# A change to a kernel

A Trainium2 kernel in Tile for eight cores. Each change is traced through the code before it is run; then its result is given, and at the end why.

## The inputs

From the reference program:

~~~python
D_MODEL = 1024
BATCH = 1
SEQ = 512
DEPTH = 2
CHUNK = 64
N_MEM = 256
SB_HEADS = 8
SB_HEAD_DIM = 64
SB_WIDTH = SB_HEADS * SB_HEAD_DIM
SB_BLOCK = 128
CV_WIDTH = D_MODEL // 2
CV_KERNEL = 31
SC_WIDTH = D_MODEL // 2
SC_KERNEL = 3
N_BRANCH = 3
OFF_SB = 0
OFF_CV = OFF_SB + 3 * SB_WIDTH
OFF_SC = OFF_CV + 2 * CV_WIDTH
OFF_GATE = OFF_SC + 3 * SC_WIDTH
IN_WIDTH = OFF_GATE + N_BRANCH * D_MODEL
XA_HEADS = 4
XA_HEAD_DIM = D_MODEL // XA_HEADS
PEER_HEADS = 8
N_KEYS = 128
N_EXPERTS = N_KEYS * N_KEYS
PEER_KEY_DIM = 128
PEER_TOPK = 16
PEER_BLOCK = 128
kernel_name = "hybrid_sb_conformer_shortconv_peer_block"
_drawn_inputs = setup_float32
def setup_float32(seed: int = 0) -> dict:
    key = jax.random.key(0)
    ks = jax.random.split(key, 24)
    f32 = jnp.float32
    nrm = lambda k, shape, s: jax.random.normal(k, shape, f32) * s
    gain = lambda k, shape: 1.0 + 0.01 * jax.random.normal(k, shape, f32)
    L, D = DEPTH, D_MODEL
    return {
        "x": jax.random.normal(ks[0], (BATCH, SEQ, D), f32),
        "mem": jax.random.normal(ks[1], (BATCH, N_MEM, D), f32),
        "norm_mix_g": gain(ks[2], (L, D)),
        "w_in": nrm(ks[3], (L, D, IN_WIDTH), D ** -0.5),
        "conv_dw_w": nrm(ks[4], (L, CV_KERNEL, CV_WIDTH), CV_KERNEL ** -0.5),
        "conv_dw_b": nrm(ks[5], (L, CV_WIDTH), 0.01),
        "conv_ln_g": gain(ks[6], (L, CV_WIDTH)),
        "conv_ln_b": nrm(ks[7], (L, CV_WIDTH), 0.01),
        "sc_w": nrm(ks[8], (L, SC_KERNEL, SC_WIDTH), SC_KERNEL ** -0.5),
        "w_branch": nrm(ks[9], (L, N_BRANCH, SB_WIDTH, D), SB_WIDTH ** -0.5),
        "b_gate": nrm(ks[10], (L, N_BRANCH * D), 0.01),
        "w_out": nrm(ks[11], (L, D, D), D ** -0.5),
        "norm_xa_g": gain(ks[12], (L, D)),
        "norm_mem_g": gain(ks[13], (L, D)),
        "xa_wq": nrm(ks[14], (L, D, D), D ** -0.5),
        "xa_wkv": nrm(ks[15], (L, D, 2 * D), D ** -0.5),
        "xa_wo": nrm(ks[16], (L, D, D), D ** -0.5),
        "norm_ffn_g": gain(ks[17], (L, D)),
        "peer_wq": nrm(ks[18], (L, D, PEER_HEADS * 2 * PEER_KEY_DIM), D ** -0.5),
        "peer_keys": nrm(ks[19], (L, PEER_HEADS, 2, N_KEYS, PEER_KEY_DIM), PEER_KEY_DIM ** -0.5),
        "peer_u": nrm(ks[20], (L, N_EXPERTS, D), D ** -0.5),
        "peer_v": nrm(ks[21], (L, N_EXPERTS, D), PEER_HEADS ** -0.5),
        "final_g": gain(ks[22], (D,)),
    }
def setup_float32(seed=0):
    import zlib
    import numpy as np
    out = dict(_drawn_inputs(seed))
    spreads = {}
    factors = {'conv_ln_g': 3.082,
     'conv_ln_b': 3.306,
     'b_gate': 3.616,
     'norm_xa_g': 5.547,
     'norm_mem_g': 4.755,
     'final_g': 31.926,
     'norm_ffn_g': 3.615}
    for name, (base, spread) in spreads.items():
        noise = np.random.default_rng([zlib.crc32(name.encode()), seed]).standard_normal(out[name].shape)
        drawn = base * np.exp(spread * noise) if base else spread * noise
        out[name] = __import__('jax').numpy.asarray(drawn.astype(out[name].dtype))
    for name, factor in factors.items():
        out[name] = (out[name] * factor).astype(out[name].dtype)
    return out
def setup_inputs():
    return {k: jnp.asarray(v).astype(jnp.bfloat16) for k, v in setup_float32(0).items()}
~~~

## The kernel

This version passes the check below. Parts that the changes do not touch are left out, as marked.

~~~python
import contextlib
import ml_dtypes
import numpy as np
from concourse import bass, mybir
from concourse.kernels.custom_comms.mesh import (
    tile_mesh_allgather_device,
    tile_mesh_alltoall_device,
    tile_mesh_reducescatter_device,
)
F32 = mybir.dt.float32
BF = mybir.dt.bfloat16
I32 = mybir.dt.int32
FH = mybir.dt.float16
ALU = mybir.AluOpType
AF = mybir.ActivationFunctionType
AX = mybir.AxisListType
RG = [list(range(8))]
T8 = ("core_a", "core_b", "hbm")
DUMP = None
def input_shard_spec():
    return {
        "x": (None, T8, None),
        "conv_dw_w": (None, None, T8),
        "conv_dw_b": (None, T8),
        "sc_w": (None, None, T8),
        "peer_u": (None, T8, None),
        "peer_v": (None, T8, None),
    }
def kernel(tc, ins, outs):
    nc = tc.nc
    V, S, G, PE, SY = nc.vector, nc.scalar, nc.gpsimd, nc.tensor, nc.sync
    es = contextlib.ExitStack()
    with es:
        sb = es.enter_context(tc.tile_pool(name="sb", bufs=1))
        pp = es.enter_context(tc.tile_pool(name="pp", bufs=1, space=bass.MemoryType.PSUM))
        def T(shape, dt, tag, bufs=None):
            return sb.tile(shape, dt, name=tag, tag=tag, bufs=bufs)
        NB = {"ps": 2, "z": 4, "tp": 2}
        def PS(shape=(128, 512), dt=F32, tag="ps", bufs=None):
            return pp.tile(list(shape), dt, name=tag, tag=tag, bufs=NB[tag])
        DEP = mybir.DependencyInfo(mybir.DependencyClass.Sync, mybir.DependencyReason.DATA)
        ORD = mybir.DependencyInfo(mybir.DependencyClass.NoSync, mybir.DependencyReason.DATA)
        flight = []
        gates = []
        def ld(out, in_, depth=3):
            i = SY.dma_start(out=out, in_=in_).ins
            if flight:
                tc.add_manual_dep(i, flight[-1].name, ORD, reason="order")
            if len(flight) >= depth:
                tc.add_manual_dep(i, flight[-depth].name, DEP, reason="pace")
            for g in gates:
                tc.add_manual_dep(i, g.name, DEP, reason="gate")
            gates.clear()
            flight.append(i)
        @contextlib.contextmanager
        def after(*insts):
            with contextlib.ExitStack() as st:
                for i in insts:
                    if i is not None:
                        st.enter_context(tc.issue_after(i.ins))
                yield
        def gate(i):
            gates.append(i.ins)
        def dump(name, ap):
            if DUMP is not None:
                d = nc.dram_tensor("dbg_" + name, list(ap.shape), ap.dtype, kind="ExternalOutput")
                nc.sync.dma_start(out=d[tuple(slice(None) for _ in ap.shape)], in_=ap)
        def bc(ap, shape):
            return ap.to_broadcast(list(shape))
        i128 = np.arange(128)
        lt = (i128[:, None] < i128[None, :]).astype(np.float32)
# ... lines 72 to 90 left out
        xin = T([64, 1024], BF, "f2", 3)
        SY.dma_start(out=xin[:, :], in_=ins["x"][0, :, :])
        cons = T([128, 1032], BF, "cons")
        S.dma_start(out=cons[:, :], in_=cst_d[:, :])
        ident, ntri, nones, mask01, mbias, onesD, onesC, ones2 = (cons[:, 128 * i:128 * i + 128] for i in range(8))
        ones2 = ones2[0:2, :]
        mixrow = T([16, 128], BF, "scb")
        SY.dma_start(out=mixrow[:, :], in_=ins["norm_mix_g"][:, :].rearrange("l (k p) -> (l k) p", p=128))
        identh = T([128, 128], FH, "identh")
        iota_i = T([128, 128], I32, "iota_i")
# ... lines 101 to 104 left out
        MAGIC = float(0x5F1FFFF9)
        RC = 0.703952253
        def add_eps(ps, which):
            PE.matmul(ps, lhsT=ones2, rhs=bc(cons[0:2, 1024 + which:1025 + which], (2, ps.shape[-1])), start=False, stop=True)
        def rsq(out, m):
            y = T([128, 64], F32, "rsy")
            t = T([128, 64], F32, "rst")
            n = out.shape[-1]
            rsq2(out, m, y[:, 0:n], t[:, 0:n])
        def rsq2(out, m, y, t):
            V.tensor_scalar(y.bitcast(I32), m.bitcast(I32), -0.5, MAGIC, ALU.mult, ALU.add)
            V.tensor_tensor(t, y, y, ALU.mult)
            V.scalar_tensor_tensor(t, t, -1.0, m, ALU.mult, ALU.mult)
            V.scalar_tensor_tensor(y, t, 2.38924456, y, ALU.add, ALU.mult)
            V.tensor_tensor(t, y, y, ALU.mult)
            V.scalar_tensor_tensor(t, t, -0.5 * RC ** 3, m, ALU.mult, ALU.mult)
            return V.scalar_tensor_tensor(out, t, 1.5 * RC, y, ALU.add, ALU.mult)
        prow = T([78, 128], BF, "cand")
        r = 0
        prow_at = {}
        for nm, rows in (("norm_xa_g", 16), ("norm_mem_g", 16), ("norm_ffn_g", 16),
                         ("conv_ln_g", 8), ("conv_ln_b", 8), ("b_gate", 6), ("final_g", 8)):
            src = ins[nm]
            if nm == "final_g":
                v = src[:].rearrange("(k p) -> k p", p=128)
# ... lines 130 to 135 left out
        crow = T([70, 64], BF, "ccode")
        G.dma_start(out=crow[0:62, :], in_=ins["conv_dw_w"][:, :, :].rearrange("l k c -> (l k) c"))
        G.dma_start(out=crow[62:68, :], in_=ins["sc_w"][:, :, :].rearrange("l k c -> (l k) c"))
        G.dma_start(out=crow[68:70, :], in_=ins["conv_dw_b"][:, :])
        pid = SY.partition_id()
        r = prow_at["b_gate"]
        for l in range(2):
            SY.dma_start(out=prow[r + 3 * l:r + 3 * l + 3, :],
                         in_=ins["b_gate"][l, :].rearrange("(n c) -> n c", c=1024)[:, bass.ds(pid * 128, 128)])
        def load_wm(l):
            wm = T([128, 8, 512], BF, "wm")
            wsrc = ins["w_in"][l, :, 0:4096].rearrange("(k p) (g c) -> k p g c", p=128, c=512)
            for k in range(8):
                ld(out=wm[:, k, :].rearrange("p (g c) -> p g c", c=64),
                             in_=wsrc[k][:, :, bass.ds(pid * 64, 64)], depth=4)
            return wm
        def load_wg(l):
            wg = T([128, 8, 384], BF, "wg")
            wsrc = ins["w_in"][l, :, 4096:7168].rearrange("(k p) c -> p k c", p=128)
            for n in (2, 1, 0):
                ld(out=wg[:, :, n * 128:n * 128 + 128], in_=wsrc[:, :, bass.ds(pid * 128 + 1024 * n, 128)])
            return wg
        def load_sq(src, tag, parts=4):
            w = T([128, 8, 1024], BF, tag)
            v = src.rearrange("(k p) c -> p k c", p=128)
            st = 8 // parts
            for i in range(parts):
                ld(out=w[:, i * st:(i + 1) * st, :], in_=v[:, i * st:(i + 1) * st, :])
            return w
        def load_rows(dram, l, g, tag):
            t = T([128, 4, 1024], BF, tag)
            v = dram[l, g * 512:(g + 1) * 512, :].rearrange("(a p) d -> p a d", p=128)
            for h in range(2):
                ld(out=t[:, 2 * h:2 * h + 2, :], in_=v[:, 2 * h:2 * h + 2, :])
            return t
        W = {}
        def load_first(l):
            W["wm", l] = load_wm(l)
            W["wg", l] = load_wg(l)
        def load_mix(l):
            wb = ins["w_branch"]
            w01 = T([128, 8, 1024], BF, "R0")
            w2 = T([128, 4, 1024], BF, "R1")
            for n in (2, 1, 0):
                dst = w2[:, :, :] if n == 2 else w01[:, n * 4:n * 4 + 4, :]
                for h in range(2):
                    ld(out=dst[:, 2 * h:2 * h + 2, :],
                       in_=wb[l, n, :, :].rearrange("(a p) d -> p a d", p=128)[:, 2 * h:2 * h + 2, :])
                if n == 1 and l == 0:
                    wkv_load()
                if n == 2 and l == 1:
                    W["wout", l] = load_sq(ins["w_out"][l, :, :], "R2")
            W["wbr", l] = (w01, w2)
            if l == 0:
                W["wout", l] = load_sq(ins["w_out"][l, :, :], "R2")
        def load_xa(l):
            W["wq", l] = load_sq(ins["xa_wq"][l, :, :], "R3")
            W["wo", l] = load_sq(ins["xa_wo"][l, :, :], "R4")
        MEM = {}
        def mem_load():
            mbuf = T([128, 4096], BF, "UT0")
            mraw = mbuf[:, 0:2048].rearrange("p (a d) -> p a d", a=2)
            ld(out=mraw, in_=ins["mem"][0, :, :].rearrange("(a p) d -> p a d", p=128))
            MEM["m"] = (mraw, mbuf[:, 2048:4096].bitcast(F32).rearrange("p (b n) -> p b n", b=4))
        mem_load()
        W["wm", 0] = load_wm(0)
# ... lines 202 to 209 left out
        def params():
            V.tensor_copy(identh[:, :], ident)
            pt = PS([128, 78], BF, "tp")
            PE.transpose(pt[:, :], prow[:, :], ident[0:78, 0:78])
            V.tensor_copy(pcol[:, :], pt[:, :])
            a0 = prow_at["conv_ln_g"]
            V.tensor_scalar(hcol[:, :], pcol[:, a0:a0 + 22], 0.5, None, ALU.mult)
        def conv_params():
            V.tensor_tensor(I2[:, :], ident[:, 0:64], ident[:, 64:128], ALU.add)
            pt = PS([128, 70], BF, "tp")
            for h in range(2):
                PE.transpose(pt[64 * h:64 * h + 64, :], crow[:, :], ident[0:70, 0:70])
            V.tensor_copy(ccol[:, :], pt[:, :])
        def gcol(nm, l):
            if nm == "norm_mix_g":
                return mixg[:, 8 * l:8 * l + 8]
            o = prow_at[nm] + 8 * l
            return pcol[:, o:o + 8]
        def build_diag(l):
            w2 = T([128, 18], F32, "w2")
# ... lines 230 to 237 left out
            V.tensor_tensor(dg[:, :, :], bc(I2[:, :].unsqueeze(1), (128, 18, 64)),
                            bc(w2[:, :].unsqueeze(2), (128, 18, 64)), ALU.mult)
            return dg
        hT = T([128, 8, 64], F32, "hT")
        px = PS([128, 8, 64], BF, "tp")
# ... lines 243 to 251 left out
            V.tensor_tensor(hg[:, :, :], hT[:, :, :], bc(gc.unsqueeze(2), (128, 8, 64)), ALU.mult)
            ms = PS([128, 64])
            for k in range(8):
                PE.matmul(ms[:, :], lhsT=onesD, rhs=sq[:, k, :], start=k == 0, stop=False)
            add_eps(ms[:, :], 0)
            mse = T([128, 64], F32, "mse", 2)
            rsq(mse[:, :], ms[:, :])
            mb = bc(mse[:, :].unsqueeze(1), (128, 8, 64))
            r2 = V.tensor_tensor(out, hg[:, :, :], mb, ALU.mult)
            if lo is not None:
                V.tensor_tensor(hg[:, :, :], hg[:, :, :], mb, ALU.mult)
                V.tensor_tensor(lo, hg[:, :, :], out, ALU.subtract)
            W["rms"] = (r1, r2)
        KVs = T([128, 2, 3, 256], FH, "KVs")
        def wkv_load():
            wkv = T([128, 2, 2, 8, 128], BF, "UV3")
            MEM["w"] = wkv
            wkv_load_l(0)
        def wkv_load_l(l):
            for b in range(2):
                ld(out=MEM["w"][:, l, b, :, :], in_=ins["xa_wkv"][l, :, 1024 * b:1024 * b + 1024]
                   .rearrange("(k p) c -> p k c", p=128)[:, :, bass.ds(pid * 128, 128)])
        def mem_prep():
            mraw, mt = MEM["m"]
            mT = T([128, 8, 256], BF, "UT2")
            mh = T([128, 2, 8, 256], BF, "UT3")
            ml = T([128, 2, 8, 256], BF, "UT1")
            msr = T([128, 4], F32, "msr")
            for a in range(2):
                S.activation(mT[:, 4 * a:4 * a + 4, :].rearrange("p a b -> p (a b)"), mraw[:, a, :], AF.Square,
                             accum_out=msr[:, a:a + 1])
            V.tensor_scalar(msr[:, 0:2], msr[:, 0:2], 1.0 / 1024, 1e-6, ALU.mult, ALU.add)
            rsq(msr[:, 2:4], msr[:, 0:2])
            for kk in range(2):
                pm = PS([128, 4, 256], BF, "tp")
                for j in range(4):
                    for a in range(2):
                        PE.transpose(pm[:, j, a * 128:(a + 1) * 128],
                                     mraw[:, a, (4 * kk + j) * 128:(4 * kk + j + 1) * 128], ident)
                V.tensor_copy(mT[:, 4 * kk:4 * kk + 4, :], pm[:, :, :])
            sq = ml[:, 0, :, :]
            S.activation(sq, mT[:, :, :], AF.Square)
            pr = PS([128, 256], F32, "tp")
            for k in range(8):
                PE.matmul(pr[:, :], lhsT=onesD, rhs=sq[:, k, :], start=k == 0, stop=False)
            add_eps(pr[:, :], 0)
            rsq2(mt[:, 0, :], pr[:, :], mt[:, 1, :], mt[:, 2, :])
            for l in range(2):
                g = gcol("norm_mem_g", l)
                for k in range(8):
                    if l == 0:
                        S.mul(mh[:, l, k, :], mT[:, k, :], g[:, k:k + 1])
                    else:
                        G.tensor_scalar(mh[:, l, k, :], mT[:, k, :], g[:, k:k + 1], None, ALU.mult)
                    if l == 0:
                        V.scalar_tensor_tensor(ml[:, l, k, :], mT[:, k, :], g[:, k:k + 1], mh[:, l, k, :],
                                               ALU.mult, ALU.subtract)
                    else:
                        G.tensor_scalar(mt[:, 3, :], mT[:, k, :], g[:, k:k + 1], None, ALU.mult)
                        G.tensor_tensor(ml[:, l, k, :], mt[:, 3, :], mh[:, l, k, :], ALU.subtract)
            MEM["p"] = (mh, ml, msr, mt)
        def mem_kv(l):
            wkv = MEM["w"]
            mh, ml, msr, mt = MEM["p"]
            pk = PS([128, 256], F32, "tp")
            for k in range(16):
                PE.matmul(pk[:, :], lhsT=wkv[:, l, 0, k % 8, :], rhs=(mh, ml)[k // 8][:, l, k % 8, :],
                          start=k == 0, stop=k == 15)
            pv = PS([128, 2, 128], F32, "tp")
            for mb in range(2):
                for k in range(16):
                    PE.matmul(pv[:, mb, :], lhsT=(mh, ml)[k // 8][:, l, k % 8, mb * 128:(mb + 1) * 128],
                              rhs=wkv[:, l, 1, k % 8, :], start=k == 0, stop=k == 15)
            tk = mt[:, 2 + l, :]
            V.tensor_tensor(tk, pk[:, :], mt[:, 0, :], ALU.mult)
            S.copy(KVs[:, l, 0, :], tk)
            V.tensor_tensor(KVs[:, l, 2, :], tk, KVs[:, l, 0, :], ALU.subtract)
            for mb in range(2):
                V.tensor_scalar(KVs[:, l, 1, mb * 128:(mb + 1) * 128], pv[:, mb, :], msr[:, 2 + mb:3 + mb], None, ALU.mult)
        SITES = ((0, 0, 3), (2, 6, 9))
        T1 = AHEAD = 13
        def mixer(l):
            wm, wg = W["wm", l], W.get(("wg", l))
            xn = T([128, 8, 64], FH, "b1", 3)
            rms(gcol("norm_mix_g", l), xn[:, :, :])
            gate(W["rms"][1])
            if l == 0:
                W["wg", 0] = load_wg(0)
                wg = W["wg", 0]
                load_mix(0)
                wkv_load_l(1)
            else:
                load_u(1)
            X = T([128, 8, 8, 64], FH, "ZA")
            tile_mesh_allgather_device(tc, X[:, :, :, :].rearrange("p s k t -> p s (k t)"),
                                       xn[:, :, :].rearrange("p k t -> p (k t)"), "R p f -> S p R f", replica_groups=RG)
            if l == 0:
                with after(*W["rms"]):
                    params()
                    mem_prep()
            MZ = T([128, 4096], FH, "ZB")
            sp = MZ[:, 0:1280]
            at = MZ[:, 1280:2560]
            qT = MZ[0:64, 2560:3072]
            kT = MZ[0:64, 3072:3584]
            vS = MZ[:, 3584:3840]
            YG = T([128, 4096], FH, "HF")
            Y12 = YG[0:64, 0:1024].rearrange("p (s n t) -> p s n t", s=8, n=2)
            Y0 = YG[0:64, 1024:1536].rearrange("p (s t) -> p s t", s=8)
            Y12r = YG[64:128, 0:1024]
            Y0r = YG[64:128, 1024:1536]
            GT = YG[:, 1536:3072].rearrange("p (n s t) -> p n s t", s=8, n=3)
            def proj(ps, w, lo, hi):
                r = None
                for k in range(8):
                    i = PE.matmul(ps, lhsT=w[:, k, lo:hi], rhs=X[:, :, k, :], start=k == 0, stop=k == 7)
                    r = r or i
                return r
            p_qk = PS()
            first = proj(p_qk[:, :], wm, 0, 128)
            with after(first):
                if l == 0:
                    conv_params()
                dg = build_diag(l)
            S.mul(qT, p_qk[0:64, :], 0.125)
            V.tensor_copy(kT, p_qk[64:128, :])
            zs = []
            for i in range(4):
                z = PS(tag="z")
                PE.matmul(z[:, 128 * i:512], lhsT=kT[:, 128 * i:128 * i + 128], rhs=qT[:, 128 * i:512],
                          start=True, stop=False, skip_group_check=True)
                zs.append(z)
            offs = [0, 512, 896, 1152]
            for i in (3, 2, 1, 0):
                n = 512 - 128 * i
                S.activation(sp[:, offs[i]:offs[i] + n], zs[i][:, 128 * i:512], AF.Softplus)
                V.tensor_tensor(sp[:, offs[i]:offs[i] + 128], sp[:, offs[i]:offs[i] + 128], mask01, ALU.mult)
            p_c = PS()
            proj(p_c[:, :], wm, 192, 320)
            th = T([64, 512], F32, "f2", 3)
            S.activation(th[:, :], p_c[64:128, :], AF.Tanh, scale=0.5)
            ub = YG[:, 3072:3614]
            V.memset(ub[0:64, 0:30], 0.0)
            V.memset(ub[64:128, 0:14], 0.0)
            V.memset(ub[64:128, 526:528], 0.0)
            V.scalar_tensor_tensor(ub[0:64, 30:542], th[:, :], 1.0, p_c[0:64, :], ALU.add, ALU.mult)
            V.tensor_copy(ub[64:128, 14:526], ub[0:64, 30:542])
            p_x = PS([64, 512])
            proj(p_x[:, :], wm, 448, 512)
            xs = T([128, 512], FH, "b1", 3)
            S.copy(xs[64:128, :], p_x[:, :])
            p_b = PS()
            proj(p_b[:, :], wm, 320, 448)
# ... lines 405 to 447 left out
                V.tensor_copy(Yc[64 * h2:64 * h2 + 64, :, 1:3, :], Yv[:, :, h2, :, :])
            uc = Yc[:, :, 1, :]
            p_m = PS([128, 64])
            for a in range(4):
                PE.matmul(p_m[:, :], lhsT=onesC, rhs=uc[:, a, :], start=a == 0, stop=a == 3)
            mean = T([128, 64], F32, "mse", 2)
            V.tensor_copy(mean[:, :], p_m[:, :])
            xc = T([128, 4, 64], F32, "f2", 3)
            V.tensor_tensor(xc[:, :, :], uc, bc(mean[:, :].unsqueeze(1), (128, 4, 64)), ALU.subtract)
            xq = T([128, 4, 64], BF, "b1", 3)
            V.tensor_tensor(xq[:, :, :], xc[:, :, :], xc[:, :, :], ALU.mult)
            p_q = PS([128, 64])
            for a in range(4):
                PE.matmul(p_q[:, :], lhsT=onesC, rhs=xq[:, a, :], start=a == 0, stop=False)
            add_eps(p_q[:, :], 1)
            rs = T([128, 64], F32, "mse", 2)
            rsq(rs[:, :], p_q[:, :])
            V.tensor_tensor(xc[:, :, :], xc[:, :, :], bc(hcol[:, 4 * l:4 * l + 4].unsqueeze(2), (128, 4, 64)), ALU.mult)
            V.tensor_tensor(xc[:, :, :], xc[:, :, :], bc(rs[:, :].unsqueeze(1), (128, 4, 64)), ALU.mult)
            V.tensor_tensor(xc[:, :, :], xc[:, :, :], bc(hcol[:, 8 + 4 * l:12 + 4 * l].unsqueeze(2), (128, 4, 64)), ALU.add)
            tt = T([128, 4, 64], F32, "f2", 3)
            S.activation(tt[:, :, :], xc[:, :, :], AF.Tanh)
            V.scalar_tensor_tensor(uc, tt[:, :, :], 1.0, xc[:, :, :], ALU.add, ALU.mult)
            if l == 1:
                KVt = load_kv(1)
            w01, w2 = W["wbr", l]
            Yw = Y0r.rearrange("p (a two t) -> p a two t", two=2, t=64)
            for h2 in range(2):
                V.tensor_copy(Yc[64 * h2:64 * h2 + 64, :, 0, :], Yw[:, :, h2, :])
            def gate_proj(j):
                p_g = PS()
                proj(p_g[:, :], wg, j * 128, j * 128 + 128)
                return S.activation(GT[:, j, :, :], p_g[:, :].rearrange("p (s t) -> p s t", t=64), AF.Tanh,
                                    bias=hcol[:, 16 + 3 * l + j:17 + 3 * l + j], scale=0.5)
            def branch(n):
                p_p = PS([128, 8, 64], tag="z")
                for d in range(8):
                    for a in range(4):
                        wsl = w01[:, n * 4 + a, d * 128:(d + 1) * 128] if n < 2 else w2[:, a, d * 128:(d + 1) * 128]
                        i = PE.matmul(p_p[:, d, :], lhsT=wsl, rhs=Yc[:, a, n, :], start=a == 0, stop=a == 3)
                return p_p, i
            def merge(n, p_p):
                mm = T([128, 512], F32, "f2", 3)
                W["m%d" % n] = V.scalar_tensor_tensor(mm[:, :], GTr[n][:, :].rearrange("p r t -> p (r t)"), 1.0,
                                       p_p[:, :, :].rearrange("p a b -> p (a b)"), ALU.add, ALU.mult)
                return mm
            def gate_xchg(n):
                tile_mesh_alltoall_device(tc, GTr[n], GT[:, n, :, :], replica_groups=RG)
            GTr = {}
            gate_proj(2)
            gate_proj(1)
            gt = gate_proj(0)
            GTf = T([128, 3, 8, 64], FH, "wg")
            GTr = [GTf[:, n, :, :] for n in range(3)]
            tile_mesh_alltoall_device(tc, GTf[:, 1:3, :, :], GT[:, 1:3, :, :], "R P n S F -> S P n R F", replica_groups=RG)
            gate_xchg(0)
            p2, _ = branch(2)
            p1, _ = branch(1)
            p0, po = branch(0)
            W["gt"], W["po"] = gt, po
            if l == 0:
                with after(gt, po):
                    mem_kv(0)
                KVt = load_kv(0)
            trans_u(l, 0, SITES[l][0], po, gt)
            m2 = merge(2, p2)
            m1 = merge(1, p1)
            V.tensor_tensor(m1[:, :], m1[:, :], m2[:, :], ALU.add)
            m0 = merge(0, p0)
            if l == 0:
                gate(W["m0"])
                load_xa(0)
                load_u(0)
            mg = T([128, 8, 64], FH, "b1", 3)
            for h in range(2):
                cs = slice(256 * h, 256 * h + 256)
                V.tensor_tensor(mg[:, 4 * h:4 * h + 4, :].rearrange("p a b -> p (a b)"), m0[:, cs], m1[:, cs], ALU.add)
            W["pe_mix", l] = dense(W["wout", l], mg, 0.5)
            dump(f"hmix{l}", hT[:, :, :])
            trans_u(l, SITES[l][0], SITES[l][1], W["pe_mix", l])
            return KVt
        def dense(w, act, scale):
            p_h = PS([128, 8, 64])
            for d in range(8):
                for k in range(8):
                    r = PE.matmul(p_h[:, d, :], lhsT=w[:, k, d * 128:(d + 1) * 128], rhs=act[:, k, :], start=k == 0, stop=k == 7)
                if d % 4 == 3:
                    hv = hT[:, d - 3:d + 1, :]
                    V.scalar_tensor_tensor(hv, p_h[:, d - 3:d + 1, :], scale, hv, ALU.mult, ALU.add)
            return r
        def load_kv(l):
            KV = T([128, 8, 2, 256], FH, "ZB")
            KL = T([128, 8, 256], FH, "wm")
            kvo = KV[:, :, :, :].rearrange("p s a b -> p s (a b)")
            with tc.collective(replica_groups=RG, shared_outs=[kvo, KL[:, :, :]], sems=2) as cc:
                cc.remote_dma_broadcast_einops(kvo, KVs[:, l, 0:2, :].rearrange("p a b -> p (a b)"), remote_sem=cc.sems[0],
                                               repeat="R p f -> S p R f")
                cc.remote_dma_broadcast_einops(KL[:, :, :], KVs[:, l, 2, :], remote_sem=cc.sems[1],
                                               repeat="R p f -> S p R f")
                cc.wait_inc(cc.sems[0], 16, acquire=[kvo])
                cc.wait_inc(cc.sems[1], 16, acquire=[KL[:, :, :]])
            return KV, KL
        def xattn(l, KVt):
            KV, KL = KVt
            hn = T([128, 8, 64], FH, "b1", 3)
            hl = T([128, 8, 64], FH, "b1", 3)
            rms(gcol("norm_xa_g", l), hn[:, :, :], hl[:, :, :])
            w = W["wq", l]
            p_q = PS([128, 8, 64])
            for hx in (hn, hl):
                for d in range(8):
                    for k in range(8):
                        PE.matmul(p_q[:, d, :], lhsT=w[:, k, d * 128:(d + 1) * 128], rhs=hx[:, k, :],
                                  start=hx is hn and d == 0 and k == 0, stop=hx is hl and k == 7, skip_group_check=True)
            q = T([128, 8, 64], FH, "b1", 3)
            for h in range(2):
                hs = slice(4 * h, 4 * h + 4)
                V.tensor_scalar(q[:, hs, :], p_q[:, hs, :], 1.0 / 16, None, ALU.mult)
            ql = T([128, 8, 64], FH, "b1", 3)
            for h in range(2):
                hs = slice(4 * h, 4 * h + 4)
                V.scalar_tensor_tensor(ql[:, hs, :], p_q[:, hs, :], 1.0 / 16, q[:, hs, :], ALU.mult, ALU.subtract)
            p_s = PS([128, 2, 256])
            for hp in range(2):
                for hh in range(2):
                    hd = 2 * hp + hh
                    for e in range(6):
                        sc_i = PE.matmul(p_s[64 * hp:64 * hp + 64, hh, :], lhsT=(q, q, ql)[e // 2][:, 2 * hd + e % 2, :],
                                  rhs=KL[:, 2 * hd + e % 2, :] if e // 2 == 1 else KV[:, 2 * hd + e % 2, 0, :],
                                  start=e == 0, stop=e == 5)
            trans_u(l, SITES[l][1], SITES[l][2], sc_i)
            nmx = T([128, 2], F32, "nmx")
            V.reduce_max(nmx[:, :], p_s[:, :, :], axis=AX.X)
            V.tensor_scalar(nmx[:, :], nmx[:, :], -1.0, None, ALU.mult)
            ssum = T([128, 2], F32, "ssum")
            ex = T([128, 2, 256], F32, "f2", 3)
            for hh in range(2):
                S.activation(ex[:, hh, :], p_s[:, hh, :], AF.Exp, bias=nmx[:, hh:hh + 1], accum_out=ssum[:, hh:hh + 1])
            V.reciprocal(ssum[:, :], ssum[:, :])
            a = T([128, 2, 256], FH, "b1", 3)
            for hh in range(2):
                V.tensor_scalar(a[:, hh, :], ex[:, hh, :], ssum[:, hh:hh + 1], None, ALU.mult)
            p_t = PS([128, 4, 128], FH)
            for hh in range(2):
                for mb in range(2):
                    PE.transpose(p_t[:, 2 * hh + mb, :], a[:, hh, mb * 128:(mb + 1) * 128], identh[:, :])
            aT = T([128, 4, 128], FH, "b1", 3)
            V.tensor_copy(aT[:, :, :], p_t[:, :, :])
            p_o = PS([128, 8, 64])
            for hd in range(4):
                hp, hh = hd // 2, hd % 2
                for cb in range(2):
                    for mb in range(2):
                        PE.matmul(p_o[:, 2 * hd + cb, :],
                                  lhsT=KV[:, 2 * hd + cb, 1, mb * 128:mb * 128 + 128],
                                  rhs=aT[:, 2 * hh + mb, 64 * hp:64 * hp + 64], start=mb == 0, stop=mb == 1)
            o = T([128, 8, 64], FH, "b1", 3)
            V.tensor_copy(o[:, :, :], p_o[:, :, :])
            W["pe_xa", l] = dense(W["wo", l], o, 1.0)
            dump(f"hxa{l}", hT[:, :, :])
        def load_u(l):
            W["u", l] = [load_rows(ins["peer_u"], l, g, f"UV{g}") for g in range(4)]
        def load_v(l):
            W["v", l] = [load_rows(ins["peer_v"], l, g, f"UV{g}") for g in range(4)]
        def load_peer(l):
            kk2 = T([128, 2, 16, 128], BF, "R1")
            kraw = kk2[:, 0, :, :]
            wp = ins["peer_wq"][l, :, :].rearrange("(k p) c -> p k c", p=128)
            res = []
            for i, tag in enumerate(("R0", "R2")):
                t = T([128, 8, 1024], BF, tag)
                for j in range(4):
                    ld(out=t[:, 2 * j:2 * j + 2, :], in_=wp[:, 2 * j:2 * j + 2, i * 1024:(i + 1) * 1024])
                res.append(t)
            W["pwq", l] = res
            ld(out=kraw, in_=ins["peer_keys"][l, :, :, :, :].rearrange("h q n c -> n (h q) c"))
            W["kraw", l] = kk2
        def trans_u(l, lo, hi, *behind):
            if lo == hi:
                return
            if lo == 0:
                W["UT", l] = [T([128, 8, 512], BF, f"UT{g}") for g in range(4)]
            UT = W["UT", l]
            with after(*behind):
                for e in range(lo, hi):
                    raw = W["u", l][e // 4]
                    for h in range(2):
                        p_t = PS([128, 4, 128], BF, "tp")
                        for k in range(4):
                            PE.transpose(p_t[:, k, :], raw[:, e % 4, (4 * h + k) * 128:(4 * h + k + 1) * 128], ident)
                        S.copy(UT[e // 4][:, 4 * h:4 * h + 4, (e % 4) * 128:(e % 4 + 1) * 128], p_t[:, :, :])
        def trans_k(l):
            with after(W["pe_xa", l]):
                trans_k_(l)
        def trans_k_(l):
            kT = W["kraw", l][:, 1, :, :]
            for hb in range(2):
                p_t = PS([128, 8, 128], BF, "tp")
                for j in range(8):
                    PE.transpose(p_t[:, j, :], W["kraw", l][:, 0, 8 * hb + j, :], ident)
                S.copy(kT[:, 8 * hb:8 * hb + 8, :], p_t[:, :, :])
            W["kT", l] = kT
        SEGS = ((0, 1, 16, 0), (1, 2, 8, 16), (3, 2, 4, 32), (5, 11, 2, 40))
        NC_ = 62
        def peer(l):
            hn = T([128, 8, 64], FH, "b1", 3)
            rms(gcol("norm_ffn_g", l), hn[:, :, :])
            gate(W["rms"][1])
            load_v(l)
            if l == 0:
                load_xa(1)
            HF = T([128, 8, 8, 64], FH, "HF")
            tile_mesh_allgather_device(tc, HF[:, :, :, :].rearrange("p s k t -> p s (k t)"),
                                       hn[:, :, :].rearrange("p k t -> p (k t)"), "R p f -> S p R f", replica_groups=RG)
            PT = T([128, 4096], FH, "wm")
            q = PT[:, 0:1024].rearrange("p (a t) -> p a t", t=64)
            key = PT[:, 1024:3072].bitcast(F32).rearrange("p (a n) -> p a n", n=128)
            kreg = PT[:, 1024:3072].bitcast(F32)
            sreg = PT[:, 3072:4096].bitcast(F32)
            for b in range(2):
                p_q = PS([128, 8, 64])
                for d in range(8):
                    for k in range(8):
                        PE.matmul(p_q[:, d, :], lhsT=W["pwq", l][b][:, k, d * 128:(d + 1) * 128], rhs=hn[:, k, :],
# ... lines 672 to 700 left out
            for i0, ni, nj, off in SEGS:
                def o(t):
                    return t[:, :, off:off + ni * nj].rearrange("p a (i j) -> p a i j", j=nj)
                def s1(t):
                    return bc(t[:, :, 0, i0:i0 + ni].unsqueeze(3), (128, 4, ni, nj))
                def s2(t):
                    return bc(t[:, :, 1, 0:nj].unsqueeze(2), (128, 4, ni, nj))
                V.tensor_tensor(o(cand), s1(va), s2(va), ALU.add)
                V.tensor_tensor(o(cc), s1(code), s2(code), ALU.bitwise_or)
# ... lines 710 to 738 left out
            dump(f"gb{l}", gb[:, :, :])
            trans_u(l, SITES[l][2], T1, W["pe_xa", l])
            UT = W["UT", l]
            Z = [T([128, 8, 512], FH, "ZA"), T([128, 8, 512], FH, "ZB")]
            def u_tile(e):
                if e + AHEAD < 16 and e + AHEAD >= T1:
                    trans_u(l, e + AHEAD, e + AHEAD + 1)
                p_a = PS(tag="z")
                for k in range(8):
                    PE.matmul(p_a[:, :], lhsT=UT[e // 4][:, k, (e % 4) * 128:(e % 4 + 1) * 128], rhs=HF[:, :, k, :],
                              start=k == 0, stop=k == 7)
                S.activation(Z[e // 8][:, e % 8, :], p_a[:, :], AF.Gelu)
# ... lines 751 to 754 left out
            OH = [T([128, 2, 128, 16], FH, "UT0"), T([128, 2, 128, 16], FH, "UT1")]
            GS = T([128, 4, 2048], FH, "R2")
            GR = T([128, 4, 2048], FH, "R0")
# ... lines 758 to 760 left out
                for j in range(2):
                    V.tensor_tensor(oh[:, j, :, :], iotaE[:, :, :], bc(gb[:, 1 + j, tsl].unsqueeze(1), (128, 128, 16)),
                                    ALU.is_equal)
                V.tensor_tensor(oh[:, 0, :, :], oh[:, 0, :, :], bc(gb[:, 0, tsl].unsqueeze(1), (128, 128, 16)), ALU.mult)
                gsv = GS[:, q4, :].rearrange("p (e t) -> p e t", t=16)
                for t4 in range(4):
                    p_g = PS([128, 4, 128])
                    for j in range(4):
                        t = t4 * 4 + j
                        PE.matmul(p_g[:, j, :], lhsT=oh[:, 1, :, t], rhs=oh[:, 0, :, t], start=True, stop=True)
                    dst = gsv[:, :, t4 * 4:t4 * 4 + 4]
                    src = p_g[:, :, :].rearrange("p t e -> p e t")
                    S.copy(dst, src)
                tile_mesh_alltoall_device(tc, GR[:, q4, :].rearrange("p (s f) -> p s f", s=8),
                                          GS[:, q4, :].rearrange("p (s f) -> p s f", s=8), replica_groups=RG)
                for e in range(8 + 2 * q4, 10 + 2 * q4):
                    u_tile(e)
            for ec in range(2):
                for q4 in range(4):
                    grv = GR[:, q4, :].rearrange("p (s e t) -> p e s t", s=8, t=16)
                    zv = Z[ec][:, :, :].rearrange("p e (s t) -> p e s t", t=64)[:, :, :, 16 * q4:16 * q4 + 16]
                    zm = V.tensor_tensor(zv, zv, grv[:, ec * 8:ec * 8 + 8, :, :], ALU.mult)
            if l == 0:
                load_mix(1)
            YS = T([128, 2, 2048], FH, "UT2")
            yr = T([128, 2, 256], FH, "scb")
            Vt = W["v", l]
            for hf in range(2):
                for db in range(4):
                    p_y = PS([128, 2, 256], tag="ps" if hf and db < 2 else "z")
                    for j in range(2):
                        d = 2 * db + j
                        for e in range(16):
                            zv = Z[e // 8][:, e % 8, :].rearrange("p (s t) -> p s t", t=64)[:, :, 32 * hf:32 * hf + 32]
                            PE.matmul(p_y[:, j, :], lhsT=Vt[e // 4][:, e % 4, d * 128:(d + 1) * 128], rhs=zv,
                                      start=e == 0, stop=e == 15)
                    if hf == 0:
                        dst = YS[:, 0, :].rearrange("p (s d t) -> p s d t", s=8, t=32)[:, :, 2 * db:2 * db + 2, :]
                    else:
                        dst = YS[:, 1, 1024 * (db // 2):1024 * (db // 2) + 1024].rearrange(
                            "p (s d t) -> p s d t", s=8, t=32)[:, :, 2 * (db % 2):2 * (db % 2) + 2, :]
                    src = p_y[:, :, :].rearrange("p d (s t) -> p s d t", t=32)
                    if db % 2:
                        V.tensor_copy(dst, src)
                    else:
                        S.copy(dst, src)
                    if hf == 0 and db < 3 or db % 2 == 0:
                        continue
                    d0, d1 = (0, 8) if hf == 0 else (2 * db - 2, 2 * db + 2)
                    n = 32 * (d1 - d0)
                    tile_mesh_reducescatter_device(
                        tc, yr[:, hf, 32 * d0:32 * d1],
                        YS[:, hf, :].rearrange("p (s f) -> p s f", s=8)[:, :, 32 * d0:32 * d1] if hf == 0 else
                        YS[:, hf, 1024 * (db // 2):1024 * (db // 2) + 1024].rearrange("p (s f) -> p s f", s=8),
                        "R p S f -> S p f", replica_groups=RG)
                    hv = hT[:, d0:d1, 32 * hf:32 * hf + 32]
                    V.tensor_tensor(hv, hv, yr[:, hf, 32 * d0:32 * d1].rearrange("p (d t) -> p d t", t=32), ALU.add)
            dump(f"hffn{l}", hT[:, :, :])
        for l in range(2):
            KVt = mixer(l)
            load_peer(l)
            if l == 0:
                with after(W["pe_mix", 0]):
                    mem_kv(1)
            xattn(l, KVt)
            trans_k(l)
            peer(l)
        fn = T([128, 8, 64], BF, "b1", 3)
        o = prow_at["final_g"]
        rms(pcol[:, o:o + 8], fn[:, :, :])
        p_f = PS([128, 4, 128], BF, "tp")
        for k in range(8):
            PE.transpose(p_f[64 * (k // 4):64 * (k // 4) + 64, k % 4, :], fn[:, k, :], ident)
        fs = T([128, 512], BF, "b1", 3)
        V.tensor_copy(fs[:, :], p_f[:, :, :].rearrange("p a b -> p (a b)"))
        FA = T([128, 2, 8, 256], BF, "HF")
        with tc.collective(replica_groups=RG, shared_outs=[FA[:, 0, :, :], FA[:, 1, :, :]], sems=2) as cc:
            for c in range(2):
                cc.remote_dma_broadcast_einops(FA[:, c, :, :], fs[:, 256 * c:256 * c + 256], remote_sem=cc.sems[c],
                                               repeat="R p f -> S p R f")
            for c in range(2):
                cc.wait_inc(cc.sems[c], 16, acquire=[FA[:, c, :, :]])
        for c in range(2):
            for hh in range(2):
                (SY, S)[hh].dma_start(
                    out=outs[0][0, :, hh * 512 + c * 256:hh * 512 + c * 256 + 256].rearrange("(s t) d -> t s d", t=64),
                    in_=FA[64 * hh:64 * hh + 64, c, :, :])
~~~

## The check

Each version is built for the chip and then run in the instruction-level simulator with its race detector on. The run must end, and the outputs must be finite and agree with the reference within bounds. A version can fail by a data race, a semaphore race, a deadlock, NaN or inf, wrong values, a read of memory that it has not written, or a refusal by the build. The simulator fills memory that was never written with NaN and refuses most reads of bytes that still belong to an earlier tile. Tile gives a tile its slot at its first write; tiles of one tag take their slots in the order in which the code first writes them, while other ready work may be reordered; a deadlock over slots is found when the kernel is built.

## Change 1, to the kernel above

~~~diff
--- before.py
+++ after.py
@@ -311,6 +311,8 @@
                         G.tensor_tensor(ml[:, l, k, :], mt[:, 3, :], mh[:, l, k, :], ALU.subtract)
             MEM["p"] = (mh, ml, msr, mt)
         def mem_kv(l):
+            mem_evac(l, mem_mm(l))
+        def mem_mm(l):
             wkv = MEM["w"]
             mh, ml, msr, mt = MEM["p"]
             pk = PS([128, 256], F32, "tp")
@@ -322,13 +324,17 @@
                 for k in range(16):
                     PE.matmul(pv[:, mb, :], lhsT=(mh, ml)[k // 8][:, l, k % 8, mb * 128:(mb + 1) * 128],
                               rhs=wkv[:, l, 1, k % 8, :], start=k == 0, stop=k == 15)
+            return pk, pv
+        def mem_evac(l, kvp):
+            pk, pv = kvp
+            mh, ml, msr, mt = MEM["p"]
             tk = mt[:, 2 + l, :]
             V.tensor_tensor(tk, pk[:, :], mt[:, 0, :], ALU.mult)
             S.copy(KVs[:, l, 0, :], tk)
             V.tensor_tensor(KVs[:, l, 2, :], tk, KVs[:, l, 0, :], ALU.subtract)
             for mb in range(2):
                 V.tensor_scalar(KVs[:, l, 1, mb * 128:(mb + 1) * 128], pv[:, mb, :], msr[:, 2 + mb:3 + mb], None, ALU.mult)
-        SITES = ((0, 0, 3), (2, 6, 9))
+        SITES = ((0, 0, 0), (2, 6, 9))
         T1 = AHEAD = 13
         def mixer(l):
             wm, wg = W["wm", l], W.get(("wg", l))
@@ -339,7 +345,7 @@
                 W["wg", 0] = load_wg(0)
                 wg = W["wg", 0]
                 load_mix(0)
-                wkv_load_l(1)
+                W["wq", 0] = load_sq(ins["xa_wq"][0, :, :], "R3")
             else:
                 load_u(1)
             X = T([128, 8, 8, 64], FH, "ZA")
@@ -507,8 +513,7 @@
             W["gt"], W["po"] = gt, po
             if l == 0:
                 with after(gt, po):
-                    mem_kv(0)
-                KVt = load_kv(0)
+                    kvp = mem_mm(0)
             trans_u(l, 0, SITES[l][0], po, gt)
             m2 = merge(2, p2)
             m1 = merge(1, p1)
@@ -516,12 +521,16 @@
             m0 = merge(0, p0)
             if l == 0:
                 gate(W["m0"])
-                load_xa(0)
-                load_u(0)
+                wkv_load_l(1)
+                W["wo", 0] = load_sq(ins["xa_wo"][0, :, :], "R4")
+                W["u", 0] = [load_ug(0, 0)]
             mg = T([128, 8, 64], FH, "b1", 3)
             for h in range(2):
                 cs = slice(256 * h, 256 * h + 256)
                 V.tensor_tensor(mg[:, 4 * h:4 * h + 4, :].rearrange("p a b -> p (a b)"), m0[:, cs], m1[:, cs], ALU.add)
+            if l == 0:
+                mem_evac(0, kvp)
+                KVt = load_kv(0)
             W["pe_mix", l] = dense(W["wout", l], mg, 0.5)
             dump(f"hmix{l}", hT[:, :, :])
             trans_u(l, SITES[l][0], SITES[l][1], W["pe_mix", l])
@@ -576,6 +585,9 @@
                                   rhs=KL[:, 2 * hd + e % 2, :] if e // 2 == 1 else KV[:, 2 * hd + e % 2, 0, :],
                                   start=e == 0, stop=e == 5)
             trans_u(l, SITES[l][1], SITES[l][2], sc_i)
+            if l == 0:
+                with after(sc_i):
+                    kvp = mem_mm(1)
             nmx = T([128, 2], F32, "nmx")
             V.reduce_max(nmx[:, :], p_s[:, :, :], axis=AX.X)
             V.tensor_scalar(nmx[:, :], nmx[:, :], -1.0, None, ALU.mult)
@@ -593,6 +605,8 @@
                     PE.transpose(p_t[:, 2 * hh + mb, :], a[:, hh, mb * 128:(mb + 1) * 128], identh[:, :])
             aT = T([128, 4, 128], FH, "b1", 3)
             V.tensor_copy(aT[:, :, :], p_t[:, :, :])
+            if l == 0:
+                mem_evac(1, kvp)
             p_o = PS([128, 8, 64])
             for hd in range(4):
                 hp, hh = hd // 2, hd % 2
@@ -605,8 +619,10 @@
             V.tensor_copy(o[:, :, :], p_o[:, :, :])
             W["pe_xa", l] = dense(W["wo", l], o, 1.0)
             dump(f"hxa{l}", hT[:, :, :])
+        def load_ug(l, g):
+            return load_rows(ins["peer_u"], l, g, f"UV{g}")
         def load_u(l):
-            W["u", l] = [load_rows(ins["peer_u"], l, g, f"UV{g}") for g in range(4)]
+            W["u", l] = [load_ug(l, g) for g in range(4)]
         def load_v(l):
             W["v", l] = [load_rows(ins["peer_v"], l, g, f"UV{g}") for g in range(4)]
         def load_peer(l):
@@ -820,9 +836,10 @@
             KVt = mixer(l)
             load_peer(l)
             if l == 0:
-                with after(W["pe_mix", 0]):
-                    mem_kv(1)
+                W["u", 0] += [load_ug(0, 1), load_ug(0, 2)]
             xattn(l, KVt)
+            if l == 0:
+                W["u", 0].append(load_ug(0, 3))
             trans_k(l)
             peer(l)
         fn = T([128, 8, 64], BF, "b1", 3)
~~~

### Trace

1. The hunks, in order.
   - `mem_kv` splits into `mem_mm` (matmuls into two `tp` tiles, `pk` and `pv`) and `mem_evac` (V and S work into `KVs`).
   - `SITES[0]` goes from `(0, 0, 3)` to `(0, 0, 0)`.
   - Early in mixer 0, `wkv_load_l(1)` is replaced by the `wq` load into R3.
   - After the branches, `mem_kv(0)` and `load_kv(0)` shrink to `mem_mm(0)`.
   - After `gate(W["m0"])`, the loads are `wkv_load_l(1)`, `wo` into R4, and expert rows 0 into UV0.
   - After `mg`, `mem_evac(0, kvp)` and `load_kv(0)` appear.
   - In `xattn`, `mem_mm(1)` follows the scores and `mem_evac(1, kvp)` follows `aT`.
   - `load_ug` is factored out of `load_u`.
   - In the outer loop, rows 1 and 2 load before `xattn`, row 3 after it.

2. Names. `mem_evac` unpacks `pk, pv = kvp` and reloads `mh, ml, msr, mt` from `MEM["p"]`, which `mem_prep` set. In the mixer, `kvp` is bound and used only under `l == 0`; the same holds in `xattn`. `KVt` is bound on layer 0 by the moved `load_kv(0)` and on layer 1 by the unchanged `KVt = load_kv(1)`, both before `return KVt`. `load_ug` is a local of `kernel`, bound before the final loop calls the mixer. `mem_kv` remains defined but has no printed caller. All names resolve.

3. PSUM slots: can holding `pk` and `pv` longer starve `tp`, which has `"tp": 2`? For layer 0, between `mem_mm(0)` and `mem_evac(0)` the code has `trans_u(0, 0, 0, ...)`, three `merge` calls, loads and `mg`. That `trans_u` returns at `if lo == hi`, so no `tp` tile is asked for. For layer 1, between `mem_mm(1)` and `mem_evac(1)` stand the softmax and `p_t = PS([128, 4, 128], FH)`, whose tag is the default `ps`. The next `tp` tile is in `trans_k_`, after the evacuation. Two tiles fill two slots and both are freed by V and S work that needs no further `tp` slot.

4. Banks. `pk` is 256 fp32, 1 KiB; `pv` is 2 x 128 fp32, 1 KiB; each sits in its own padded bank. The Trainium skill's PSUM page says a start matmul clears written-bits over the whole bank and leaves the data. In `pv`, group `mb=0` runs k=0..15 to its end before `mb=1` starts, so clearing the bits harms no open group. `pk` is complete before its later reader. The delayed evacuation changes no accumulation.

5. Who writes `wkv` before each read? `load_mix(0)` at n=1 calls `wkv_load()`, which creates the UV3 tile and loads `[:, 0]`. `mem_mm(0)` reads only `wkv[:, 0, ...]`. The l=1 half is now written by `wkv_load_l(1)` after `merge(0, p0)` in the code, and `mem_mm(1)` in `xattn(0)` comes later still, so the DMA-to-matmul dependency is tracked. The two halves are disjoint bytes, so loading one beside `mem_mm(0)` conflicts with nothing.

6. UV3 handover. The chain is `wkv`, then `load_ug(0, 3)`, then `load_v` row 3. The last `wkv` access is in `mem_mm(1)`, inside `xattn(0)`; `W["u", 0].append(load_ug(0, 3))` stands after that call. Had row 3 loaded before `xattn`, its SY DMA would precede the last reader in code, but it does not. In bytes, `wkv` is 2*2*8*128 = 4096 bf16 per partition and `load_rows` is 4*1024 = 4096, so the slot size is unchanged.

7. Does the SY order close a cycle with that slot? The chain through `ld` is: `wkv` l=1, `wo`, u0, `peer_wq` halves, keys, u1, u2, u3, v0 to v3, `load_xa(1)`. u3 waits for `mem_mm(1)`, which needs `sc_i`, `wkv` l=1, `mh`, `ml` and two `tp` slots. `sc_i` needs `wq` (issued in mixer 0) and `KVt`. None needs a load at or behind u3. The `peer_wq` load into R2 waits for the mix `dense`, whose operands `wout` and `mg` also lie earlier. `m0`, the gate on `wkv_load_l(1)`, depends on branches and the gate exchange. No back edge appears.

8. UV0 to UV2 and `load_v`. The index `W["u", l][e // 4]` requires list order g0, g1, g2, g3: one list, then `+=` two, then `append`, giving four entries before `peer(0)`. `load_v(0)` is written in code before `trans_u(0, 0, 13)` reads u0. The release of u0 depends on all accessors, including later ones, so v0 waits for those transposes. The transposes need u loads, `tp` slots and UT slots only; u3, needed at e=12, is ahead of v0 on SY. For e=13, 14, 15 the calls come from `u_tile(0)` to `u_tile(2)`, which need `HF` and `UT`, not the expert values. No cycle.

9. Is `W["UT", 0]` ever allocated when the early sites vanish? The three calls with `(0, 0)` return early, before the `lo == 0` branch. In `peer`, `trans_u(l, SITES[l][2], T1, ...)` is `trans_u(0, 0, 13)`, so `lo == 0` allocates four tiles, and `UT = W["UT", l]` is read on the next line. It transposes e = 0 to 12; `u_tile` adds 13 to 15. All 16 chunks are written. Layer 1 keeps 0-2, 2-6, 6-9, 9-13, 13-16.

10. UT tags against the memory operands. `mt` lives in UT0, `ml` in UT1, `mh` in UT3; their last readers are `mem_mm(1)` and `mem_evac(1)` in `xattn(0)`. The first new UT write is now in `peer(0)`, after both. `tk` is `mt[:, 2]` for l=0 and `mt[:, 3]` for l=1; `mt[:, 0]`, read as the scale, is written only by `rsq2` and is not overwritten between.

11. `KVs` and the exchange. `mem_evac(0)` writes `KVs[:, 0, 0]`, `[0, 2]` and both halves of `[0, 1]` before `load_kv(0)` broadcasts them. `mem_evac(1)` writes `KVs[:, 1]`, other bytes, and `load_kv(1)` in mixer 1 follows it. KV takes ZB from `MZ` and KL takes `wm` from `wm(0)`; the move later in the code adds no new tenant between. Its semaphores and the `acquire` lists are unchanged.

12. R3 and legality. The `wq` load becomes earlier; in the printed code the first R3 writer of layer 0 is this load, and `load_xa(1)` in `peer(0)` follows `xattn`. Every moved instruction keeps its engine and operands: V and S read PSUM, and G gets none. `after(gt, po)` around matmuls alone merely leaves no ACT instruction to order. No tile grows.

13. Weighing. No fault was found. The riskiest new access is the row-3 load over `wkv` in UV3, closed by `W["u", 0].append(load_ug(0, 3))` standing after `xattn(l, KVt)`; the held `tp` pair is closed by the early return in `trans_u`. The forecast is that the version passes, with remaining doubt in scheduling that the left-out lines could affect.

Verdict before the run: it passes the check (chance of passing: 87 in 100).

### Result

The version passed the check.

## Why change 1 passed

A near version deadlocked:

~~~text
concourse.bass_interp.DeadlockException: Deadlock detected!
Tile HF_2404 (needed by I-2452, InstMemset from kernel.py::400) is waiting for a slot of tag 'HF' (without tag= or offset=, a tile's tag is its name) of pool 'sb' (bufs=1); all of that tag's slots are held by HF_1335.
Tile UV3_777 (needed by I-778, InstDMACopy from kernel.py::46) is waiting for a slot of tag 'UV3' (without tag= or offset=, a tile's tag is its name) of pool 'sb' (bufs=1); all of that tag's slots are held by UV3_194.
If the tiles on a line above must be live at the same time, raise bufs= for their tag or give some of them another tag.
[cut]
~~~

From that version to this one:

~~~diff
--- before.py
+++ after.py
@@ -335,5 +335,5 @@
             for mb in range(2):
                 V.tensor_scalar(KVs[:, l, 1, mb * 128:(mb + 1) * 128], pv[:, mb, :], msr[:, 2 + mb:3 + mb], None, ALU.mult)
-        SITES = ((0, 0, 3), (2, 6, 9))
+        SITES = ((0, 0, 0), (2, 6, 9))
         T1 = AHEAD = 13
         def mixer(l):
@@ -522,7 +522,7 @@
             if l == 0:
                 gate(W["m0"])
+                wkv_load_l(1)
                 W["wo", 0] = load_sq(ins["xa_wo"][0, :, :], "R4")
-                load_u(0)
-                wkv_load_l(1)
+                W["u", 0] = [load_ug(0, 0)]
             mg = T([128, 8, 64], FH, "b1", 3)
             for h in range(2):
@@ -586,4 +586,7 @@
                                   start=e == 0, stop=e == 5)
             trans_u(l, SITES[l][1], SITES[l][2], sc_i)
+            if l == 0:
+                with after(sc_i):
+                    kvp = mem_mm(1)
             nmx = T([128, 2], F32, "nmx")
             V.reduce_max(nmx[:, :], p_s[:, :, :], axis=AX.X)
@@ -603,4 +606,6 @@
             aT = T([128, 4, 128], FH, "b1", 3)
             V.tensor_copy(aT[:, :, :], p_t[:, :, :])
+            if l == 0:
+                mem_evac(1, kvp)
             p_o = PS([128, 8, 64])
             for hd in range(4):
@@ -615,6 +620,8 @@
             W["pe_xa", l] = dense(W["wo", l], o, 1.0)
             dump(f"hxa{l}", hT[:, :, :])
+        def load_ug(l, g):
+            return load_rows(ins["peer_u"], l, g, f"UV{g}")
         def load_u(l):
-            W["u", l] = [load_rows(ins["peer_u"], l, g, f"UV{g}") for g in range(4)]
+            W["u", l] = [load_ug(l, g) for g in range(4)]
         def load_v(l):
             W["v", l] = [load_rows(ins["peer_v"], l, g, f"UV{g}") for g in range(4)]
@@ -830,7 +837,8 @@
             load_peer(l)
             if l == 0:
-                with after(W["pe_mix", 0]):
-                    mem_kv(1)
+                W["u", 0] += [load_ug(0, 1), load_ug(0, 2)]
             xattn(l, KVt)
+            if l == 0:
+                W["u", 0].append(load_ug(0, 3))
             trans_k(l)
             peer(l)
~~~

The easiest place to break was the UV3 slot. `wkv_load()` puts `wkv` there, `wkv_load_l(1)` fills its second half later, and expert rows 3 want the same single slot.

Rule, from the code and the message: UV3 has one slot, and a tile keeps it until all its accesses are done. In `ld`, `tc.add_manual_dep(i, flight[-1].name, ORD, reason="order")` chains each load behind the one before.

The near version wrote `load_u(0)` before `wkv_load_l(1)`. Rows 3 then needed UV3 freed, which needed the second-half load and its reader. That load stood behind rows 3 in the chain. The message shows it: `UV3_777`, needed by an `InstDMACopy` issued from `ld`, waits while `UV3_194` holds the slot. These are likely rows 3 and `wkv`. The HF line is likely downstream.

Here `wkv_load_l(1)` precedes `wo` and `W["u", 0] = [load_ug(0, 0)]`. Its reader `kvp = mem_mm(1)` is inside `xattn`, and `W["u", 0].append(load_ug(0, 3))` follows `xattn(l, KVt)`. Every `wkv` access therefore precedes rows 3, and nothing it needs stands behind them. The original kernel also kept `load_u(0)`, but protected it by calling `wkv_load_l(1)` right after `load_mix(0)`.

On a chip. No chip run of this version is shown, and a pass in the simulator leaves that open.

The trace in hindsight. The forecast was right, for the real cause. Steps 6 and 7 decided it: the UV3 handover and the order of the `ld` chain.

Step 3 is false in "both are freed by V and S work": the only readers of `pk` and `pv` in `mem_evac` are the V `tensor_tensor` and `tensor_scalar`. Step 12 is false in "V and S read PSUM" for the moved instructions: `S.copy(KVs[:, l, 0, :], tk)` reads `tk`, which lies in SBUF. Step 8 is false in "The transposes need u loads, `tp` slots and UT slots only": `trans_u(l, SITES[l][2], T1, W["pe_xa", l])` also queues them behind `W["pe_xa", 0]`, which needs no expert values. None of these affects the outcome.

The clean build settles the doubt over slots and left-out scheduling lines that step 13 kept open.

To carry over. When a load into part of a long-lived tile moves within an ordered load chain, check that it and the tile's last reader need nothing behind the next load that wants the same slot.
